# A change to a kernel

A Trainium2 kernel in raw Bass. Each change is traced through the code before it is run; then its result is given, and at the end why.

## The inputs

From the reference program:

~~~python
D_MODEL = 1024
BATCH = 1
SEQ = 256
DEPTH = 2
D_MIX = D_MODEL
HEAD_DIM = 64
RET_HEADS = 4
RET_WIDTH = RET_HEADS * HEAD_DIM
RET_CHUNK = 128
ROPE_BASE = 10000.0
NSA_HEADS = 8
NSA_KV_HEADS = 2
NSA_GROUP = NSA_HEADS // NSA_KV_HEADS
NSA_WIDTH = NSA_HEADS * HEAD_DIM
NSA_KV_WIDTH = NSA_KV_HEADS * HEAD_DIM
CMP_LEN = 32
CMP_STRIDE = 16
SEL_LEN = 64
N_SELECT = 16
WINDOW = 512
NSA_QBLOCK = 64
N_BRANCH = 3
FORCE_SCORE = 1.0e4
LRU_WIDTH = D_MIX - RET_WIDTH - NSA_WIDTH
LRU_BLOCKS = 4
LRU_BLOCK_DIM = LRU_WIDTH // LRU_BLOCKS
CONV_WIDTH = 4
LRU_C = 8.0
DEEPNORM_ALPHA = (2.0 * DEPTH) ** 0.25
DEEPNORM_BETA = (8.0 * DEPTH) ** -0.25
LN_EPS = 1e-5
IN_SIZES = (RET_WIDTH,) * 4 + (NSA_WIDTH,) + (NSA_KV_WIDTH,) * 6 + (NSA_WIDTH, NSA_HEADS * N_BRANCH, LRU_WIDTH, LRU_WIDTH)
D_IN = sum(IN_SIZES)
IN_SPLIT_POINTS = tuple(int(v) for v in np.cumsum(IN_SIZES)[:-1])
N_MIXERS = 2
DSW_GROUPS = ((128, 1), (512, 4), (2048, 16))
DSW_N_GROUPS = len(DSW_GROUPS)
def setup_inputs(seed=0):
    out = dict(first_inputs(seed))
    for name, value in second_inputs(seed + 1).items():
        if name != "x":
            out[name + "_2"] = value
    return out
def setup_inputs(seed=0):
    import zlib
    import numpy as np
    out = dict(_drawn_inputs(seed))
    spreads = {}
    factors = {'nsa_cmp_pos': 4.6,
     'lru_conv_b': 4.727,
     'lru_b_a': 8.0,
     'lru_b_x': 8.0,
     'norm_mix_2': 6.167,
     'norm_ffn_2': 3.516,
     'a_q_gain_2': 8.0,
     'a_k_gain_2': 8.0,
     'b_q_gain_2': 8.0,
     'b_k_gain_2': 8.0}
    for name, (base, spread) in spreads.items():
        noise = np.random.default_rng([zlib.crc32(name.encode()), seed]).standard_normal(out[name].shape)
        drawn = base * np.exp(spread * noise) if base else spread * noise
        out[name] = __import__('jax').numpy.asarray(drawn.astype(out[name].dtype))
    for name, factor in factors.items():
        out[name] = (out[name] * factor).astype(out[name].dtype)
    return out
~~~

## The kernel

This version passes the check below. Parts that the changes do not touch are left out, as marked.

~~~python
import math
from contextlib import ExitStack
import numpy as np
import concourse.bass as bass
from concourse import mybir
S = 256
TT = S // 128
D = 1024
KD = D // 128
HD = 64
LAYERS = 2
D_IN = 3352
# ... lines 13 to 55 left out
def build(nc, dram, out):
# ... lines 57 to 112 left out
        before = sum(d["last"] for d in BLOCKS[:b])
# ... lines 114 to 137 left out
    with ctx:
# ... lines 139 to 303 left out
        pair_hi = sem("pair_hi")
        pair_lo = sem("pair_lo")
        t_ready = sem("t_ready")
        pt_a = sem("pt_a")
        pt_d = sem("pt_d")
        o_ready = sem("o_ready")
        held_done = sem("held_done")
        lru_x = sem("lru_x")
        lru_xc = sem("lru_xc")
        lru_z = sem("lru_z")
        ret_done = sem("ret_done")
        lru_th = sem("lru_th")
        lru_nla = sem("lru_nla")
        lru_at = sem("lru_at")
        lru_v2 = sem("lru_v2")
        lru_m = sem("lru_m")
        lru_y = sem("lru_y")
        h_done = sem("h_done")
        hh_done = sem("hh_done")
        hl_done = sem("hl_done")
        qk_norm = sem("qk_norm")
        ssq_done = sem("ssq_done")
        rstd_done = sem("rstd_done")
        x_new = sem("x_new")
        out_done = sem("out_done")
        lam_abs = sem("lam_abs")
        lam_e = sem("lam_e")
        dve_step = sem("dve_step")
        small_in = sem("small_in")
        lru_in = sem("lru_in")
        gate_in = sem("gate_in")
        FOLD_BANK = [ps_mid[:, 512 * i:512 * i + 512] for i in range(5)] + [ps7]
        def bias_of(u):
            if u >= DSW_HEADS:
                return bias_T[:, S * (u % 4):S * (u % 4) + S]
            return bias_T[:, 768 * (u % 4):768 * (u % 4) + 768] if u % 4 < 2 else y[:, u % 4 - 2, 0:768]
        def folded(q, i, at):
            c0 = 1536 * (1 - q) + 256 * i + (0, 128, 1024)[at]
            step = (512, 512, 128)[at]
            return [qkv[:, :, c0 + step * j:c0 + step * j + 128] for j in range(2)], spread_columns(c0, step)
        def spread_columns(c0, step):
            v = qkv[:, 0:1, c0:c0 + 1]
            return bass.AP(v.tensor, v.offset, [v.ap[0], [step, 2], [4608, 2], [1, 128]])
        def nsa_weights(u):
            return nsa_P[:, u % 4, :] if u % 4 < 2 else y[:, u % 4 - 2, 256:640]
        def nsa_gate(i):
            return proj[:, i, COL["ng"]:COL["ng"] + 512]
        def dil_scores(e):
            return ps_mid[:, 1280 * e:1280 * e + 768], ps_mid[:, 1280 * e + 768:1280 * e + 1152]
        NEEDS = {"in0": X0, "out0": Y0, "in1": X1, "out1": Y1, "dsw": DSW_U, "dswo": DSW_Y,
                 "up0": FFN0_U, "moba": MOBA_U, "mobao": MOBA_Y, "up1": FFN1_U}
        def bank_of(a, i):
            return act_bank[i]
        def qk_block(b):
            if BLOCKS[b]["name"] == "dsw":
                i = b - FIRST["dsw"]
                return i, sq[i]
            i = (0, 1, None, 2, 3, None)[b - FIRST["moba"]]
            return 6 + i, sq[6 * (i % 2)]
        def t_bank(ph, u, g):
            return ps[u % 2] if ph == 2 else ps4
        def stage_plan(ph, p):
            return [(ps5[:, S * c:S * c + S], [0], c) for c in range(2)]
        USED_BY = ["in0", "out0", "in1", "out1", "dsw", "dswo", "up0", "moba", "mobao", "up1"]
        last_block = {}
        for b, d in enumerate(BLOCKS):
            last_block[d["name"]] = b
        def blocks(name):
            return range(FIRST[name], last_block[name] + 1)
        def free_count(b):
            return sum(d["last"] for d in BLOCKS[:b])
        BIAS_BLOCK = 0
        Y_TILES = [0, 3, 1, 2]
        Y_ORDER = [0, 1, 6, 7, 2, 3, 4, 5]
        def tiles(b, half):
            return Y_ORDER if BLOCKS[b]["use"] == "deepnorm" and half == 0 else list(range(BLOCKS[b]["kts"]))
        def stage_count(ph, p, i):
            n = len(stage_plan(ph, p))
            return STG0[ph] + n * p + n
        def split_after(b, half):
# ... lines 384 to 391 stand in the diff
        def operands(a, i):
            if i < 2 and a in (FFN0_U, FFN1_U):
                return early_acts[:, 0, 2 * i:2 * i + 2, :], early_acts[:, 1, 2 * i:2 * i + 2, :]
            return act_hi[:, 2 * i:2 * i + 2, :], act_lo[:, 2 * i:2 * i + 2, :]
        def mixed_operand(k, half):
            parts = lru_parts if k >= 6 else ret_parts if k < 2 else None
            if parts is None:
                return act_hi[:, k, 128 * half:128 * half + 128], act_lo[:, k, 128 * half:128 * half + 128]
            at = S * (k % 2) + 128 * half
            return parts[0][:, at:at + 128], parts[1][:, at:at + 128]
        def block_operand(p):
            if p < 4:
                return ((h_hi, 30, h_lo, 0), (h_hi, 31, h_lo, 1), (h_lo, 2, h_hi, 16), (h_lo, 3, h_hi, 17))[p]
            return act_hi, p, act_lo, p
        block = ctx.enter_context(nc.Block())
        @block.sync
        def _(sp):
            for c, (b, j) in enumerate(CHUNKS):
                d = BLOCKS[b]
                if c >= RAW:
                    sp.wait_ge(w_lo_done, c - RAW + 1)
                r0 = d["row0"] + 512 * j
                for c0, at, n in pieces(b):
                    src = d["w"][r0:r0 + 512, c0:c0 + n].rearrange("(k p) n -> p k n", p=128)
                    sp.dma_start(w_raw[:, c % RAW, :, at:at + n], src).then_inc(w_arrived[c % RAW], 16)
            rows = out[0].rearrange("(t p) d -> p t d", p=128)
            for half in range(2):
                sp.wait_ge(acc_free[half], free_count(NB) - 1)
            sp.dma_start(rows[:, :, 0:512], x[:, :, 0:512]).then_inc(out_done, 16)
            for half in range(2):
                sp.wait_ge(acc_free[half], free_count(NB))
                sp.dma_start(rows[:, half, 512:1024], x[:, half, 512:1024]).then_inc(out_done, 16)
            sp.wait_ge(out_done, 16 * 3)
        @block.gpsimd
        def _(pool):
            def compression_operands(l):
                if l:
                    pool.wait_ge(y_ready, 2 * l)
                    pool.wait_ge(lru_y, l)
                    pool.wait_ge(ret_done, l)
                for v in range(2):
                    pool.dma_start(cw[:, v], dram["nsa_cmp_w"][l, v].rearrange("(m q) e -> q m e", q=128)).then_inc(cw_in, 16)
                if l:
                    pool.wait_ge(x_new, TT * l)
                for v in range(2):
                    for e in range(2):
                        pool.dma_start(cmp_pos[64 * e:64 * e + 64, v, :],
                                       dram["nsa_cmp_pos"][l, v].rearrange("(m e) d -> e d m", e=2)[e]).then_inc(cw_in, 16)
                if l == 0:
                    pool.wait_ge(vec_sb, 1)
                    pool.dma_start(bias_vec[0:3, 0:8].rearrange("k h m -> h k m"), vec[0:8, 0:3, :]).then_inc(vec_out, 16)
                    pool.dma_start(bias_vec[3, 0:16], vec[0:16, 3, :]).then_inc(vec_out, 16)
                if l == 0:
                    b = FIRST[f"in{l}"] + 1
                    for half in range(2):
                        pool.wait_ge(acc_free[half], free_count(b) + 1)
                    for m in range(LAYERS):
                        for c in range(2):
                            pool.dma_start(conv_w[:, m, c], dram["lru_conv_w"][m, :, 128 * c:128 * c + 128].rearrange("k p -> p k")).then_inc(lru_in, 16)
                        for i, nm in enumerate(("lru_conv_b", "lru_b_a", "lru_b_x", "lru_lambda")):
                            pool.dma_start(lru_v[:, m, i], dram[nm][m].rearrange("(c p) -> p c", p=128)).then_inc(lru_in, 16)
                    for m in range(LAYERS):
                        for i, nm in enumerate(("lru_w_a", "lru_w_x")):
                            for n in range(4):
                                e = n % 2
                                pool.dma_start(gate_w[64 * e:64 * e + 64, m, i, n // 2, 64 * e:64 * e + 64],
                                               dram[nm][m, n]).then_inc(gate_in, 16)
            pool.dma_start(ident[:, :], dram["c_ident"]).then_inc(ident_in, 16)
            pool.memset(gate_w[:, :, :, :, :], 0.0).then_inc(gatew_zero, 1)
            pool.wait_ge(gatew_zero, 1)
            pool.memset(relb[32:33, :], 1.0).then_inc(relb_one, 1)
            pool.wait_ge(w_hi_done, 2)
            with nc.allow_non_contiguous_dma(reason="vectors of one element per partition"):
                pool.dma_start(hot[0:33], dram["c_hot"]).then_inc(hot_in, 16)
                pool.dma_start(relb[0:32, :], dram["rel_bias_2"]).then_inc(relb_in, 16)
                for dst, src in ((rope, "c_rope"), (decay, "c_decay"),
                                 (causal, "c_causal"), (cmp_mask, "c_cmp_mask"), (cmp_any, "c_cmp_any"),
                                 (head_of, "c_head_of"), (half_of, "c_half_of"), (rep, "c_rep")):
                    n = len(dst.shape)
                    pool.dma_start(dst[tuple([slice(None)] * n)], dram[src]).then_inc(consts_in, 16)
# ... lines 472 to 507 left out
        def _(pe):
# ... lines 509 to 979 left out
            def hybrid(l):
# ... lines 981 to 1007 left out
                for u in range(16):
                    ahead(AHEAD_A[u])
# ... lines 1010 to 1012 left out
                    ahead(AHEAD_B[u])
# ... lines 1014 to 1040 left out
        def _(act):
# ... lines 1042 to 1056 left out
            def take(b, half):
                d = BLOCKS[b]
                n = d["n"]
                if not d["last"] or d["use"] in ("deepnorm", "residual"):
                    return
                act.wait_ge(acc_ready, ready(b, half))
                at = bank(b, half)
                if d["name"] in ("dsw", "moba") and d["use"] == "proj":
                    act.wait_ge(rstd_done, 1 if d["name"] == "dsw" else 3)
                if d["use"] == "proj":
                    dst = proj if d["name"].startswith("in") else qkv
                    act.activation(dst[:, half, d["c0"]:d["c0"] + n], ps[at][:, 0:n], ACT.Copy,
                                   scale=1.0 if dst is proj else rstd[:, 0, half:half + 1]).then_inc(acc_free[at], 1)
                if d["use"] == "window":
                    act.activation(proj[:, half, d["c0"]:d["c0"] + 256], ps[at][:, 0:256], ACT.Copy)
                    act.activation(gate_c[:, half, :], ps[at][:, 256:280], ACT.Tanh, scale=0.5).then_inc(acc_free[at], 1)
                if d["use"] == "gate":
                    act.activation(nsa_gate(half), ps[at][:, :], ACT.Tanh, scale=0.5).then_inc(tanh_done, 1)
                if d["use"] == "qk":
                    i, squares = qk_block(b)
                    if i >= 8:
                        act.wait_ge(qk_norm, i - 1)
                    elif i == 2:
                        act.wait_ge(x_new, TT * LAYERS)
                    act.activation(qkv[:, half, d["c0"]:d["c0"] + n], ps[at][:, :], ACT.Copy)
                    act.activation(squares[:, half, :], ps[at][:, :], ACT.Square).then_inc(acc_free[at], 1)
                if d["use"] == "lru":
                    act.activation(lru_T[:, 2 * half:2 * half + 2, :].rearrange("p c n -> p (c n)"), ps[at][:, :], ACT.Copy).then_inc(acc_free[at], 1)
                if d["use"] == "relu2":
                    l = int(d["name"][-1])
                    g = HIDDEN0[l] + 2 * (b - FIRST[d["name"]]) + half
                    if g >= 2:
                        act.wait_ge(h_done, g - 1)
                    act.activation(y[:, 0, 512 * (g % 2):512 * (g % 2) + 512], ps[at][:, :], ACT.Relu).then_inc(acc_free[at], 1)
# ... lines 1091 to 1121 left out
            def splits(b, half):
                for c in split_after(b, half):
                    split_hi(c)
# ... lines 1125 to 1282 left out
                        softmax(7)
                splits(f + 8, 1)
                dil_high(3)
            def pair_high(p):
                act.wait_ge(pair_ps, 4 + p + 1)
                if p == 4:
                    act.wait_ge(acc_ready, 2 * last_block["moba"] + 2)
                hi, at, _, _ = block_operand(p)
                act.activation(hi[:, at, :], pair_bank[p % 2][:, 0:S], ACT.Copy).then_inc(pair_hi, 1)
            def block_attention():
                f = FIRST["moba"]
                after_half(f + 2, 0)
                units(3, MOBA_HEADS, start="stage")
                take(f + 2, 1)
                units(3, MOBA_HEADS, start="both")
                units(3, MOBA_HEADS, start="next")
                splits(f + 2, 1)
                take(f + 3, 0)
                def hook7():
                    take(f + 5, 0)
                    splits(f + 4, 1)
                units(3, MOBA_HEADS, {0: lambda: splits(f + 3, 0), 1: lambda: splits(f + 3, 1), 2: lambda: splits(f + 4, 0), 3: lambda: take(f + 4, 0), 4: lambda: splits(f + 4, 1), 6: lambda: splits(f + 5, 0), 8: lambda: take(f + 5, 0), 9: lambda: splits(f + 5, 1)},
                      front={1: lambda: take(f + 3, 1), 4: lambda: take(f + 4, 1), 9: lambda: take(f + 5, 1)})
                pair_high(7)
            def nsa_transposed(l, c):
                act.wait_ge(stg_ps, STG0[l] + c + 1)
                at, k = ((0, 2), None, (4, 2), None, (8, 2))[c]
                act.activation(nT[:, at:at + k, :].rearrange("p c n -> p (c n)"), nsa_bank[c][:, 0:S * k], ACT.Copy,
                               scale=HD ** -0.5 if c == 0 else 1.0).then_inc(stg_a, 1)
            def lru_exponentials():
                act.wait_ge(lam_abs, 1)
                act.activation(lam_exp[:, :], lam_exp[:, :], ACT.Exp, scale=-1.0).then_inc(lam_e, 1)
            def hybrid(l):
                gemms(f"in{l}", 2)
                b = FIRST[f"in{l}"] + 2
                splits(b, 0)
                act.wait_ge(vec_out, 32)
                nsa_transposed(l, 0)
                take(b, 0)
                take(b, 1)
                nsa_transposed(l, 2)
                nsa_transposed(l, 4)
                splits(b, 1)
                units(l, 16, start="both")
                units(l, 16, start="second pair")
                def retention_gate():
                    for half in range(2):
                        act.wait_ge(acc_free[half], free_count(b + 4))
                    act.activation(y[:, :, 0:256], proj[:, :, COL["rg"]:COL["rg"] + 256], ACT.Tanh, scale=0.5).then_inc(tanh_done, 1)
                def hook1():
                    take(b + 1, 0)
                    take(b + 1, 1)
                def hook4():
                    act.wait_ge(cmp_l, l + 1)
                    act.activation(cmp_L, cmp_L, ACT.Exp).then_inc(cmp_p, 1)
                    take(b + 2, 0)
                def hook5():
                    take(b + 2, 1)
                def hook6():
                    act.wait_ge(cmp_t, l + 1)
                    act.activation(cmp_PT, ps7[:, 0:256], ACT.Copy).then_inc(cmp_pt, 1)
                    splits(b + 2, 1)
                    if l == 0:
                        lru_exponentials()
                def hook7():
                    lru_gates(l)
                def front8():
                    act.wait_ge(o_ready, 2 * l + 1)
                    act.activation(held, ps6[:, :], ACT.Copy).then_inc(held_done, 1)
                def hook8():
                    take(b + 3, 0)
                    act.wait_ge(stg_ps, STG0[l] + 7)
                    act.activation(ret_T[:, 0:2, :].rearrange("p c n -> p (c n)"), ps7[:, :], ACT.Copy).then_inc(stg_a, 1)
                    splits(b + 3, 0)
                def hook9():
                    lru_decay(l)
                    take(b + 3, 1)
                def hook11():
                    lru_root(l)
                    retention_gate()
# ... lines 1363 to 1377 stand in the diff
                    act.wait_ge(at_ps, TRANS0[(Y0, Y1)[l]] + 1)
                    act.activation(ret_parts[0], ps7[:, :], ACT.Copy).then_inc(at_hi, 1)
                else:
                    act.wait_ge(y_ready, 2 * l + i)
                    act.wait_ge(acc_ready, 2 * last_block[f"in{l}"] + 2)
                    act.activation(act_hi[:, 2 * i:2 * i + 2, :].rearrange("p k n -> p (k n)"), nsa_gate(i - 1), ACT.Copy).then_inc(at_hi, 1)
            ret_squares = tmp_tok[:, 512:1024]
            lru_gate_out = y[:, :, 768:1024]
            def lru_gates(l):
                act.wait_ge(lru_z, l + 1)
                for i in range(2):
                    for c in range(2):
                        act.activation(lru_w[:, 1 + i, c, :], (ps7, ps5)[i][:, S * c:S * c + S], ACT.Tanh,
                                       bias=lru_hb[:, l, i, c:c + 1], scale=0.5)
                act.activation(lru_gate_out, lru_T[:, 2:4, :], ACT.Tanh, scale=0.5).then_inc(lru_th, 1)
            def lru_decay(l):
                act.wait_ge(lru_nla, l + 1)
                nla = lru_w[:, 1, :, :].rearrange("p c n -> p (c n)")
                act.activation(lru_w[:, 0, :, :].rearrange("p c n -> p (c n)"), nla, ACT.Exp, scale=-1.0)
                act.activation(lru_w[:, 3, :, :].rearrange("p c n -> p (c n)"), nla, ACT.Tanh).then_inc(lru_at, 1)
            def lru_root(l):
                act.wait_ge(lru_v2, l + 1)
                v2 = lru_w[:, 3, :, :].rearrange("p c n -> p (c n)")
                act.activation(v2, v2, ACT.Sqrt).then_inc(lru_m, 1)
            def lru_operand(l):
                act.wait_ge(lru_y, l + 1)
                act.activation(lru_parts[0], lru_w[:, 1, :, :].rearrange("p c n -> p (c n)"), ACT.Copy).then_inc(at_hi, 1)
            def square_sums(i):
                if i:
                    for half in range(2):
                        act.wait_ge(acc_free[half], free_count(FIRST[("", "up0", "moba", "up1")[i]]))
                for t in range(TT):
                    if i == 0:
                        act.wait_ge(x_new, TT * (LAYERS - 1) + t + 1)
                    ins = act.activation(y[:, t, :], x[:, t, :], ACT.Square, accum_out=rms_sum[:, t:t + 1])
                ins.then_inc(ssq_done, 1)
                if i % 2:
                    act.wait_ge(ssq_done, i + 1)
            for c in range(2):
                act.dma_start(x[:, :, 512 * c:512 * c + 512],
                              dram["x"][0, :, 512 * c:512 * c + 512].rearrange("(t p) d -> p t d", p=128)).then_inc(x_in[c], 16)
            acts_hi(X0, KD, chunks=(0, 1))
            split_hi(0)
            acts_hi(X0, KD, chunks=(2, 3))
            for c in range(1, RING - 1):
                split_hi(c)
            for l in range(LAYERS):
                hybrid(l)
                for t in range(TT):
                    splits(FIRST[f"out{l}"] + t, 0)
                    splits(FIRST[f"out{l}"] + t, 1)
                    if t:
                        take(FIRST[("in1", "dsw")[l]], 0)
                    normalized_scaled(l, t)
            gemms("dsw", 6, begin=lambda: square_sums(0))
            dilated()
            gemms("dswo", also={(1, 0): lambda: acts_hi(FFN0_U, KD, 2, (0, 1), False)})
            gemms("up0", also={(0, 0): lambda: residual_rest(FFN0_U, 2, 1)})
            gemms("down0", also={(7, 0): lambda: acts_hi(MOBA_U, KD, 1, (0, 1), False)})
            gemms("moba", 2, also={(0, 0): lambda: residual_rest(MOBA_U, 1, 2)})
            block_attention()
            gemms("mobao", also={(1, 0): lambda: acts_hi(FFN1_U, KD, 3, (0, 1), False)})
            gemms("up1", also={(0, 0): lambda: residual_rest(FFN1_U, 3, 3)})
            gemms("down1")
        @block.vector
        def _(dve):
            steps = [0]
            def done(ins):
                steps[0] += 1
                ins.then_inc(dve_step, 1)
                dve.wait_ge(dve_step, steps[0])
            def spread(ap, dims):
                return bass.AP(ap.tensor, ap.offset, [ap.ap[0], *[list(d) for d in dims]])
            def split_lo(c):
                b, j = CHUNKS[c]
                n = BLOCKS[b]["n"]
                dve.wait_ge(w_hi_done, c + 1)
                hi = w_hi[:, c % RING, :, 0:n]
                lo = w_lo[:, c % RING, :, 0:n]
                dve.tensor_tensor(lo, w_raw[:, c % RAW, :, 0:n], hi.bitcast(F), ALU.subtract).then_inc(w_lo_done, 1)
# ... lines 1458 to 1483 left out
            def take(b, half):
                d = BLOCKS[b]
                n = d["n"]
                if not d["last"]:
                    return
                at = bank(b, half)
                if d["use"] in ("deepnorm", "residual"):
                    dve.wait_ge(acc_ready, ready(b, half))
                    r = x[:, half, d["c0"]:d["c0"] + n]
                    if d["use"] == "deepnorm":
                        dve.scalar_tensor_tensor(out=r, in0=r, scalar=ALPHA, in1=ps[at][:, 0:n],
                                                 op0=ALU.mult, op1=ALU.add).then_inc(acc_free[at], 1)
                    else:
                        w = rstd[:, 1, half:half + 1] if d["name"].startswith("down") else 1.0
                        dve.scalar_tensor_tensor(out=r, in0=ps[at][:, 0:n], scalar=w, in1=r,
                                                 op0=ALU.mult, op1=ALU.add).then_inc(acc_free[at], 1)
                if d["use"] == "gate":
                    dve.wait_ge(tanh_done, 3 * int(d["name"][-1]) + half + 2)
                    dve.scalar_tensor_tensor(out=nsa_gate(half), in0=nsa_gate(half), scalar=1.0, in1=ps[at][:, :],
                                             op0=ALU.add, op1=ALU.mult).then_inc(acc_free[at], 1)
                if d["name"] == "moba" and d["use"] == "qk" and half == 1:
                    key = b - 1 in (FIRST["moba"], FIRST["moba"] + 3)
                    for t in range(TT):
                        dve.wait_ge(acc_free[bank(b, t)], freed(b, t))
                    done(dve.tensor_reduce(out=block_st[:, 5, 16 * key:16 * key + 16],
                                           in_=qk_block(b)[1].rearrange("p t (h d) -> p (t h) d", d=HD), axis=AX, op=ALU.add))
                    if key:
                        block_roots()
                        if b == FIRST["moba"] + 1:
                            block_norms(b)
                elif d["use"] == "qk" and half == 1:
                    for t in range(TT):
                        dve.wait_ge(acc_free[bank(b, t)], freed(b, t))
                    done(dve.tensor_reduce(out=st[:, 5, 0:16], in_=qk_block(b)[1].rearrange("p t (h d) -> p (t h) d", d=HD), axis=AX, op=ALU.add))
                    heads = [spread(rstd[:, i, 0:1], [(1, 2), (0, 8)]) for i in range(2)]
                    done(dve.tensor_tensor(st[:, 5, 0:16], st[:, 5, 0:16], heads[1], ALU.mult))
                    rsqrt(st[:, 5, 0:16], 1.0 / HD, 1e-6, st[:, 6, 0:16])
                    done(dve.tensor_tensor(st[:, 6, 0:16], st[:, 6, 0:16], heads[0], ALU.mult))
                    v = qkv[:, :, d["c0"]:d["c0"] + 512].rearrange("p t (h d) -> p t h d", d=HD)
                    dve.tensor_tensor(v, v, spread(st[:, 6, 0:1], [(8, 2), (1, 8), (0, HD)]), ALU.mult).then_inc(qk_norm, 1)
                if d["use"] == "relu2":
                    l = int(d["name"][-1])
                    g = HIDDEN0[l] + 2 * (b - FIRST[d["name"]]) + half
                    dve.wait_ge(acc_free[at], freed(b, half))
                    r = y[:, 0, 512 * (g % 2):512 * (g % 2) + 512]
                    dve.tensor_tensor(y[:, 1, 512 * (g % 2):512 * (g % 2) + 512], r, r, ALU.mult).then_inc(h_done, 1)
# ... lines 1530 to 1577 left out
            def splits(b, half):
                for c in split_after(b, half):
                    split_lo(c)
# ... lines 1581 to 1733 left out
            def gated_output(l, i):
                dve.wait_ge(acc_free[i], freed(FIRST[f"in{l}"] + 6, i))
                if i:
                    dve.wait_ge(o_ready, 2 * l + 2)
                else:
                    dve.wait_ge(held_done, l + 1)
                dve.tensor_tensor(nsa_gate(i), ps6 if i else held, nsa_gate(i), ALU.mult).then_inc(y_ready, 1)
# ... lines 1741 to 1871 left out
                    for e in range(2):
                        r = slice(64 * e, 64 * e + 64)
                        ins = dve.tensor_tensor(
                            spread(blk[r, v, 0, 0:1], [(32, 16), (16, 2), (1, N_CMP)]),
                            spread(nT[r, 4 + 2 * v, e:e + 1], [(2, 16), (S, 2), (16, N_CMP)]),
                            spread(cmp_pos[r, v, 0:1], [(1, 16), (0, 2), (0, N_CMP)]), ALU.add)
                    ins.then_inc(cmp_blk, 1)
            def compressed_rows(l):
                dve.wait_ge(cmp_raw, l + 1)
                dve.tensor_copy(k_c2[0:32], spread(ps7[0:32, 0:1], [(0, 2), (1, HD)]))
                dve.tensor_copy(v_c[0:32], ps7[0:32, 64:128]).then_inc(cmp_tok, 1)
            def compressed_operands(l):
                dve.wait_ge(cmp_kv, l + 1)
                dve.tensor_tensor(k_bd, spread(ps7[:, 0:1], [(16, 2), (0, 2), (1, 16)]),
                                  spread(half_of[:, 0:1], [(0, 2), (1, 2), (0, 16)]), ALU.mult)
                dve.tensor_tensor(v_bd, spread(ps7[:, 64:65], [(0, 8), (1, HD)]),
                                  spread(head_of[:, 0:1], [(1, 8), (0, HD)]), ALU.mult).then_inc(cmp_kv_used, 1)
            def compressed_logits(l):
                dve.wait_ge(cmp_s, l + 1)
                lv = cmp_L.rearrange("p (t h n) -> p t h n", t=2, h=8)
                rows = cmp_L.rearrange("p (r n) -> p r n", n=16)
                done(dve.tensor_tensor(lv, ps7[:, 0:256].rearrange("p (t h n) -> p t h n", t=2, h=8),
                                       spread(cmp_mask[:, 0, 0:1], [(16, 2), (0, 8), (1, 16)]), ALU.add))
                done(dve.tensor_reduce(out=st[:, 0, 0:16], in_=rows, axis=AX, op=ALU.max))
                dve.tensor_tensor(rows, rows, spread(st[:, 0, 0:1], [(1, 16), (0, 16)]), ALU.subtract).then_inc(cmp_l, 1)
            def compressed_weights(l):
                rows = cmp_L.rearrange("p (r n) -> p r n", n=16)
                dve.wait_ge(cmp_p, l + 1)
                done(dve.tensor_reduce(out=st[:, 1, 0:16], in_=rows, axis=AX, op=ALU.add))
                done(dve.reciprocal(st[:, 2, 0:16], st[:, 1, 0:16]))
                co = cmp_w[:, 0:16].rearrange("p (t h) -> p t h", t=2)
                done(dve.tensor_tensor(co, st[:, 2, 0:16].rearrange("p (t h) -> p t h", t=2),
                                       spread(gate_c[:, 0, 0:1], [(24, 2), (3, 8)]), ALU.mult))
                done(dve.tensor_tensor(co, co, spread(cmp_any[:, 0:1], [(1, 2), (0, 8)]), ALU.mult))
                dve.tensor_tensor(rows, rows, spread(cmp_w[:, 0:1], [(1, 16), (0, 16)]), ALU.mult).then_inc(cmp_weighted, 1)
            def hybrid(l):
                gemms(f"in{l}", 2, begin=(lambda: scale_residual(0)) if l else None)
                b = FIRST[f"in{l}"] + 2
                splits(b, 0)
                dve.wait_ge(vec_out, 32)
                dve.wait_ge(consts_in, 16 * 8)
                nsa_transposed(l, (1, 3))
                for half in range(2):
                    dve.wait_ge(acc_free[half], free_count(b + 1))
                done(dve.tensor_scalar(gate_c[:, :, :], gate_c[:, :, :], 1.0, 0.25, ALU.add, ALU.mult))
                splits(b, 1)
                nsa_transposed(l, (5,))
                units(l, 16, start="both")
                compression_rows(l)
                units(l, 16, start="second pair")
                def hook2():
                    compressed_operands(l)
                    splits(b + 1, 1)
                def hook3():
                    compressed_logits(l)
                    lru_conv(l, 0)
                def hook5():
                    compressed_weights(l)
                    lru_conv(l, 1)
                def hook6():
                    for half in range(2):
                        dve.wait_ge(acc_free[half], free_count(b + 3))
                    rotate()
                    if l == 0:
                        lru_params()
                def hook8():
                    lru_gate(l)
                    dve.wait_ge(stg_ps, STG0[l] + 8)
                    dve.tensor_copy(ret_T[:, 2:4, :].rearrange("p c n -> p (c n)"), ps5[:, :]).then_inc(stg_d, 1)
                def hook9():
                    splits(b + 3, 0)
                    decay_scores(l, 0)
                    decay_scores(l, 1)
                def hook10():
                    lru_square(l)
                    decay_scores(l, 2)
                    decay_scores(l, 3)
                    centred_values(l)
                def hook11():
                    splits(b + 3, 1)
# ... lines 1952 to 1966 stand in the diff
                if l == 0:
                    gain_products()
            def mixed_lo(l, i):
                a = (Y0, Y1)[l]
                dve.wait_ge(at_hi, ACT0[a] + Y_TILES.index(i) + 1)
                if i == 0:
                    dve.tensor_tensor(ret_parts[1], ps7[:, :], ret_parts[0].bitcast(F), ALU.subtract).then_inc(at_lo, 1)
                else:
                    dve.tensor_tensor(act_lo[:, 2 * i:2 * i + 2, :].rearrange("p k n -> p (k n)"), nsa_gate(i - 1),
                                      act_hi[:, 2 * i:2 * i + 2, :].rearrange("p k n -> p (k n)").bitcast(F), ALU.subtract).then_inc(at_lo, 1)
            lru_gate_out = y[:, :, 768:1024]
            flat_lru = [lru_w[:, i].rearrange("p c n -> p (c n)") for i in range(4)]
            def lru_conv(l, c):
                dve.wait_ge(acc_free[0], free_count(FIRST[f"in{l}"] + 3) + 1)
                if l == 0:
                    dve.wait_ge(lru_in, 16 * 6 * LAYERS)
                xc = lru_w[:, 0]
                w = conv_w[:, l, c]
                xv = lru_T[:, c, :]
                done(dve.tensor_scalar(xc[:, c, :], xv, w[:, 3:4], lru_v[:, l, 0, c:c + 1], ALU.mult, ALU.add))
                for s in (1, 2, 3):
                    ins = dve.scalar_tensor_tensor(out=xc[:, c, s:S], in0=xv[:, 0:S - s], scalar=w[:, 3 - s:4 - s],
                                                   in1=xc[:, c, s:S], op0=ALU.mult, op1=ALU.add)
                    if s < 3:
                        done(ins)
                ins.then_inc(lru_xc, 1)
            def lru_gate(l):
                dve.wait_ge(lru_th, l + 1)
                xc, th_r, ti = flat_lru[0], lru_w[:, 1], flat_lru[2]
                dve.scalar_tensor_tensor(out=ti, in0=ti, scalar=1.0, in1=xc, op0=ALU.add, op1=ALU.mult)
                for c in range(2):
                    ins = dve.tensor_scalar(th_r[:, c, :], th_r[:, c, :], 1.0, lru_sp[:, 2 * l + c:2 * l + c + 1], ALU.add, ALU.mult)
                ins.then_inc(lru_nla, 1)
                done(dve.scalar_tensor_tensor(out=lru_gate_out, in0=lru_gate_out, scalar=1.0, in1=lru_T[:, 2:4, :], op0=ALU.add, op1=ALU.mult))
            def lru_square(l):
                a, rf, tf = flat_lru[0], flat_lru[1], flat_lru[3]
                dve.wait_ge(lru_at, l + 1)
                done(dve.tensor_tensor(rf, a, a, ALU.mult))
                dve.scalar_tensor_tensor(out=tf, in0=rf, scalar=1.0, in1=tf, op0=ALU.add, op1=ALU.mult).then_inc(lru_v2, 1)
            def lru_scan(l, c):
                a, res, t = lru_w[:, 0], lru_w[:, 1], lru_w[:, 3]
                if c == 0:
                    dve.wait_ge(lru_m, l + 1)
                    done(dve.scalar_tensor_tensor(out=flat_lru[3], in0=flat_lru[3], scalar=0.5, in1=flat_lru[2], op0=ALU.mult, op1=ALU.mult))
                done(dve.tensor_tensor_scan(res[:, c, :], a[:, c, :], t[:, c, :], 0.0, ALU.mult, ALU.add))
                if c == 1:
                    dve.scalar_tensor_tensor(out=res, in0=res, scalar=0.5, in1=lru_gate_out, op0=ALU.mult, op1=ALU.mult).then_inc(lru_y, 1)
            def lru_operand(l):
                dve.wait_ge(at_hi, ACT0[2 * l + 1] + 2)
                dve.wait_ge(lru_y, l + 1)
                dve.tensor_tensor(lru_parts[1], flat_lru[1], lru_parts[0].bitcast(F), ALU.subtract).then_inc(at_lo, 1)
            def deepnorm(l, t, c):
                b = FIRST[f"out{l}"] + c
                take(b, t)
                dve.wait_ge(acc_free[c], freed(b, t))
                done(dve.bn_stats(bn[:, t, 6 * c:6 * c + 6], x[:, t, 512 * c:512 * c + 512]))
            def layer_norm(l):
                b = FIRST[f"out{l}"]
                dve.wait_ge(ln_in, 64 * (l + 1))
                if l:
                    dve.tensor_tensor(ln_fs, ln_f, spread(norm_g[:, 0, 0:1], [(0, 2), (1, KD)]), ALU.mult).then_inc(ln_fs_done, 1)
                deepnorm(l, 0, 0)
                deepnorm(l, 0, 1)
                normalize(l, 0)
                splits(b, 0)
                deepnorm(l, 1, 0)
                splits(b, 1)
                normalized_split(l, 0)
                deepnorm(l, 1, 1)
                splits(b + 1, 0)
                normalize(l, 1)
                splits(b + 1, 1)
                normalized_split(l, 1)
                if l:
                    scale_residual(l)
            def normalize(l, t):
                done(dve.bn_aggr(mv[:, t, :], bn[:, t, :]))
                rsqrt_column(mv[:, t, 1:2], 1e-5, st[:, 1, t:t + 1])
                dve.tensor_scalar(x[:, t, :], x[:, t, :], mv[:, t, 0:1], st[:, 1, t:t + 1],
                                  ALU.subtract, ALU.mult).then_inc(ln_norm, 1)
# ... lines 2047 to 2095 left out
~~~

## The check

Each version is built for the chip and then run in the instruction-level simulator with its race detector on. The run must end, and the outputs must be finite and agree with the reference within bounds. A version can fail by a data race, a semaphore race, a deadlock, NaN or inf, wrong values, a read of memory that it has not written, or a refusal by the build. The simulator fills memory that was never written with NaN and refuses most reads of bytes that still belong to an earlier tile.

## Change 1, to the kernel above

~~~diff
--- before.py
+++ after.py
@@ -384,8 +384,8 @@
             c = CHUNK0[b + 1] - 1 if half else CHUNK0[b]
             return [c + RING] if c + RING < len(CHUNKS) and (half or BLOCKS[b]["kts"] == 8) else []
         HIDDEN0 = {0: 0, 1: 16}
-        AHEAD_A = [2, 1] + [1, 1] * 6 + [0, 0]
-        AHEAD_B = [3, 0] + [3, 3] * 6 + [0, 2]
+        AHEAD_A = [2, 1] + [1, 1] * 7
+        AHEAD_B = [3, 0] + [3, 3] * 4 + [2, 2] * 2 + [1, 1]
         BLOCK_STAGED = {0: 2, 2: 3, 5: 4, 6: 5, 8: 6, 10: 7}
         BLOCK_A = [3, 2, 3, 3, 1, 1, 2, 1, 1, 0, 0, 1, 0, 1, 0, 0]
         BLOCK_B = [3, 4, 3, 3, 2, 2, 2, 2, 2, 1, 1, 0, 1, 0, 1, 0]
@@ -1363,15 +1363,15 @@
                     act.wait_ge(ro_ps, l + 1)
                     act.activation(ret_squares, ps7[:, :], ACT.Square).then_inc(ro_squares, 1)
                 def hook14():
-                    take(b + 4, 0)
                     mixed_hi(l, 0)
                     lru_operand(l)
-                    take(b + 4, 1)
-                    splits(b + 4, 1)
                 units(l, 16, {0: lambda: splits(b + 1, 0), 1: hook1, 2: lambda: splits(b + 1, 1), 3: lambda: splits(b + 2, 0), 4: hook4, 5: hook5,
                               6: hook6, 7: hook7, 8: hook8, 9: hook9, 10: lambda: splits(b + 3, 1), 11: hook11,
                               12: lambda: splits(b + 4, 0), 14: hook14}, front={8: front8})
+                take(b + 4, 0)
+                take(b + 4, 1)
                 mixed_hi(l, 1)
+                splits(b + 4, 1)
                 mixed_hi(l, 2)
             def mixed_hi(l, i):
                 if i == 0:
@@ -1952,15 +1952,15 @@
                     lru_scan(l, 0)
                     lru_scan(l, 1)
                 def hook14():
-                    take(b + 4, 0)
                     mixed_lo(l, 0)
                     lru_operand(l)
-                    gated_output(l, 0)
                 units(l, 16, {0: lambda: splits(b + 1, 0), 1: lambda: compressed_rows(l), 2: hook2, 3: hook3, 4: lambda: splits(b + 2, 0),
                               5: hook5, 6: hook6, 7: lambda: splits(b + 2, 1), 8: hook8, 9: hook9,
                               10: hook10, 11: hook11, 12: lambda: retention_norm(l), 13: lambda: splits(b + 4, 0), 14: hook14})
+                take(b + 4, 0)
+                gated_output(l, 0)
+                take(b + 4, 1)
                 mixed_lo(l, 1)
-                take(b + 4, 1)
                 gated_output(l, 1)
                 mixed_lo(l, 2)
                 splits(b + 4, 1)
~~~

### Trace

1. The diff in order.
 - `AHEAD_A` and `AHEAD_B`: counts of projection steps that the tensor engine takes around each of 16 units in `hybrid(l)`.
 - Scalar engine: `take(b + 4, 0)`, `take(b + 4, 1)` and `splits(b + 4, 1)` leave hook14. Both takes go after the loop, and the split goes after `mixed_hi(l, 1)`. Touched: banks 0 and 1, `tanh_done`, `proj` column `ng`, and one slot of `w_hi`.
 - Vector engine: `take(b + 4, 0)` and `gated_output(l, 0)` leave hook14 for the place after the loop, and `take(b + 4, 1)` moves ahead of `mixed_lo(l, 1)`. Touched: `acc_free`, `y_ready`, `held`.

2. Lengths and totals. New A is 2 + 14 = 16 entries, and new B is 2 + 8 + 4 + 2 = 16, so `AHEAD_A[u]` and `AHEAD_B[u]` stay in range for `range(16)`. Old sums are 15 + 41 = 56. New sums are 17 + 37 = 54. Running totals:
 - Old: u0 5, u1 6, u9 38, u10 42, u11 46, u12 50, u13 54, u14 54, u15 56.
 - New: u0 5, u1 6, u9 38, u10 41, u11 44, u12 47, u13 50, u14 52, u15 54.
 Up to u9 nothing differs, since each unit from 2 to 9 still takes 1 + 3.

3. What do the numbers mean for blocks? With 8 tiles and two halves a block has 16 steps. The old hook14 takes both halves of b+4, and the old total stands at 54 from u13 through u14. If b+4 ends at step 54, then b+3 ends at 38, b+2 at 22 and b+1 at 6. The hooks agree: both halves of b+1 are taken in hook1 (u1 total 6), `take(b + 2, 1)` in hook5 (u5 total 22), and `take(b + 3, 1)` in hook9 (u9 total 38). The body of `ahead` is left out, so this mapping is inferred, but it fits every hook. Under it the new table ends the input projection exactly at u15. The two dropped steps lie beyond it, probably in the output projection. How those are resumed is in lines left out.

4. Does an engine now wait inside the loop for a step not yet reached? The old hook14 takes needed step 54. In the new table that step comes at u15, so leaving them in hook14 would have risked a cycle with unit 15. Both engines now take after `units(...)` has returned, and the tensor engine can reach 54 without those takes. Banks 0 and 1 were freed for b+4 by the takes of b+3 in hooks 8 and 9.

5. The remaining in-loop reference to b+4 is `splits(b + 4, 0)`: scalar hook 12, vector hook 13. It refills the ring slot of chunk `CHUNK0[b+4]`, which must have been consumed. With halves outermost the last use is step 39 + 8 + 3 = 50, reached at u13's B, one unit after hook 12. Is one unit of lead too much? For b+2 the same use is step 18, reached at u4's B (14 + 1 + 3), while `splits(b + 2, 0)` stands in scalar hook3. That is the same distance of one unit. If chunks are outermost, the last use is step 46, reached in u12 (44 → 47). Neither layout asks for more lead than hook3 already asks, although the body of `units` that fixes the lead is unseen. `splits(b + 3, 1)` in hooks 10 and 11 needs 38, reached at u9 in both versions.

6. `retention_gate` in hook11 waits `free_count(b + 4)`, the frees of blocks before b+4. Those come from hooks 8 and 9 and do not involve the moved takes.

7. Semaphore order on `tanh_done`. Per layer, `retention_gate` gives the first increment, then the halves of the gate. `dve.wait_ge(tanh_done, 3 * int(d["name"][-1]) + half + 2)` wants 2 and 3 for l=0, and 5 and 6 for l=1. The scalar engine still issues gate, half 0, half 1, so every value has the same meaning.

8. Order on `at_hi`. `Y_TILES = [0, 3, 1, 2]` asks for mixed 0, the recurrent operand, mixed 1, mixed 2. New scalar order: hook14 gives the first two, the tail gives the last two. The order is unchanged. `mixed_lo(l, 1)` waits `ACT0[a] + 3`, met by `mixed_hi(l, 1)`.

9. Is there a cycle in the tail? Scalar: tanh 0, tanh 1, mixed_hi 1, split, mixed_hi 2. Vector: take 0, output 0, take 1, mixed_lo 1, output 1, mixed_lo 2, split.
 - Tanh 0 and 1 need only `acc_ready`.
 - Vector take 0 needs tanh 0. Output 0 needs `held_done`, given in front8, and `acc_free[0]`. It gives `y_ready` 2l+1.
 - `mixed_hi(l, 1)` waits for that and for `acc_ready` of the last block. It does not need vector take 1.
 - Output 1 waits `o_ready` 2l+2, which follows unit 15. `mixed_hi(l, 2)` then waits `y_ready` 2l+2.
 The chain ends.

10. The later split. `splits(b + 4, 1)` prepares the last input chunk + RING, a chunk of later work. It now follows `mixed_hi(l, 1)`, whose waits are filled by input steps and vector output 0. None of these needs the refilled slot. The vector partner comes after `mixed_lo(l, 2)`, which needs `mixed_hi(l, 2)`; that one follows the scalar split without waiting for the vector one. Chunk order remains increasing.

11. Are operands overwritten while the projection still reads them? `mixed_hi(l, 0)` now runs with block b+4 unfinished and has no wait on its last `acc_ready`. It writes `ret_parts[0]`, and `lru_operand` writes `lru_parts[0]`. In the old order both followed `take(b+4, 0)`, which proves half 0 done and not half 1. `mixed_operand` keeps the parts apart from `act_hi`, indexing them at `S * (k % 2)`, but their allocation is left out. Writes into `act_hi` come only in `mixed_hi(l, 1)` and later, behind `acc_wait` on `2 * last_block + 2`. Correction of the name: that wait is on `acc_ready`.

12. Read after write on the vector engine. The Trainium skill (VectorE: DVE Perf Modes) says that the drain does not make a same-engine read after write safe. `take(b + 4, 0)` writes `nsa_gate(0)` and increments its bank's `acc_free`. `gated_output` begins with `dve.wait_ge(acc_free[i], freed(FIRST[f"in{l}"] + 6, i))`, and FIRST+6 is b+4. That closes half 0, now adjacent. Half 1 has `mixed_lo(l, 1)` between and the same wait.

13. Longer life of `held`. It is written in front8 and now read after unit 15. Its storage is left out; a reuse within unit 14's or 15's work cannot be seen. `ps6` for i=1 is read after `o_ready` 2l+2 as before. Bank 0 holds the finished gate sums longer, and the score and staging banks printed (`ps4`, `ps5`, `ps_mid`, `ps6`, `ps7`) lie apart from `ps[0]` and `ps[1]`. Output blocks reuse banks 0 and 1, and their guard on the tensor engine is in left-out lines.

14. Later consumers. `compression_operands(1)` waits `y_ready` 2, which still means both halves of layer 0. No new instruction, shape or operand appears, so the build has nothing new to refuse.

15. Weighing. The counts and the moved takes match each other: steps end at 54 in u15, and the takes stand after the loop. The riskiest new access is the vector read of `nsa_gate(0)` directly after its write, closed by the `acc_free` wait in `gated_output`. The remaining doubt lies in the slot wait of `splits(b + 4, 0)`, which would be a deadlock if the lead were too short, and in the unseen storage of `held` and the parts. The forecast is a pass.

Verdict before the run: it passes the check (chance of passing: 79 in 100).

### Result

The version passed the check. It also gave the right result on a Trainium2 chip.

## Why change 1 passed

A near version deadlocked:

~~~text
DeadlockException: Deadlock detected!
simulate(): machine quiescent with 12 timeline(s) still parked — deadlock:
  Core 0: ACT waits for PE, PE waits for ACT.
  Core 0: ACT is stuck at I-6529 (Activation, kernel.py:1068): acc_ready (Sem106) is 10 and must be >= 11. PE I-1096 (Matmult, kernel.py:552) would add 1, but comes 10 instructions after I-1086, where PE is stuck; 127 more instructions would add to it.
  Core 0: PE is stuck at I-1086 (EventSemaphore, just before kernel.py:684): stg_a (Sem138) is 3 and must be >= 4. ACT I-6531 (Activation, kernel.py:1355) would add 1, but comes 1 instruction after I-6529, where ACT is stuck; 12 more instructions would add to it.
[cut]
~~~

From that version to this one:

~~~diff
--- before.py
+++ after.py
@@ -386,5 +386,5 @@
         HIDDEN0 = {0: 0, 1: 16}
         AHEAD_A = [2, 1] + [1, 1] * 7
-        AHEAD_B = [3, 0] + [3, 2] * 6 + [2, 2]
+        AHEAD_B = [3, 0] + [3, 3] * 4 + [2, 2] * 2 + [1, 1]
         BLOCK_STAGED = {0: 2, 2: 3, 5: 4, 6: 5, 8: 6, 10: 7}
         BLOCK_A = [3, 2, 3, 3, 1, 1, 2, 1, 1, 0, 0, 1, 0, 1, 0, 0]
@@ -1364,13 +1364,13 @@
                     act.activation(ret_squares, ps7[:, :], ACT.Square).then_inc(ro_squares, 1)
                 def hook14():
-                    take(b + 4, 0)
                     mixed_hi(l, 0)
                     lru_operand(l)
-                    take(b + 4, 1)
-                    splits(b + 4, 1)
                 units(l, 16, {0: lambda: splits(b + 1, 0), 1: hook1, 2: lambda: splits(b + 1, 1), 3: lambda: splits(b + 2, 0), 4: hook4, 5: hook5,
                               6: hook6, 7: hook7, 8: hook8, 9: hook9, 10: lambda: splits(b + 3, 1), 11: hook11,
                               12: lambda: splits(b + 4, 0), 14: hook14}, front={8: front8})
+                take(b + 4, 0)
+                take(b + 4, 1)
                 mixed_hi(l, 1)
+                splits(b + 4, 1)
                 mixed_hi(l, 2)
             def mixed_hi(l, i):
@@ -1953,13 +1953,13 @@
                     lru_scan(l, 1)
                 def hook14():
-                    take(b + 4, 0)
                     mixed_lo(l, 0)
                     lru_operand(l)
-                    gated_output(l, 0)
                 units(l, 16, {0: lambda: splits(b + 1, 0), 1: lambda: compressed_rows(l), 2: hook2, 3: hook3, 4: lambda: splits(b + 2, 0),
                               5: hook5, 6: hook6, 7: lambda: splits(b + 2, 1), 8: hook8, 9: hook9,
                               10: hook10, 11: hook11, 12: lambda: retention_norm(l), 13: lambda: splits(b + 4, 0), 14: hook14})
+                take(b + 4, 0)
+                gated_output(l, 0)
+                take(b + 4, 1)
                 mixed_lo(l, 1)
-                take(b + 4, 1)
                 gated_output(l, 1)
                 mixed_lo(l, 2)
~~~

The easiest place to break was hook8 in layer 0. The scalar engine runs `take(b + 3, 0)` there before the `ret_T` copy that increments `stg_a`. That take needs `acc_ready` 11, the first half of input block 5, which is step 34 with chunks outermost. The tensor engine must reach it before its wait for `stg_a` 4.

In the near version `[3, 2] * 6` brings the total to 31 after u8, and u9's A makes 32. The message shows the cycle: ACT I-6529 sees `acc_ready` 10 and needs 11. The increment in PE I-1096 comes 10 instructions after I-1086, where PE needs `stg_a` 4. ACT I-6531, which would give it, stands behind I-6529.

`AHEAD_B = [3, 0] + [3, 3] * 4 + [2, 2] * 2 + [1, 1]` gives 34 after u8, as the passing kernel did. The slower pace begins only at u10. It leaves steps 53 and 54 for u15, and for that the b+4 takes now stand after the loop. Whether the new table would pass with the takes left in hook14 is not run. The deciding rule, that an in-order stream must issue an increment before its own blocking wait if that wait depends on it, comes from the code and the message. The body of `ahead` is not printed, so the step mapping is inferred; with chunks outermost the message agrees with it.

The trace in hindsight. The forecast was right. Step 2 decided it: the totals match the passing table through u9, so u8 stays at 34, and step 4 put the later takes behind u15. The trace did not single out hook8, where `take(b + 3, 0)` precedes the `stg_a` increment; step 2 covers it only through equality of the totals. Step 15 ranked the `nsa_gate(0)` read as riskiest, but the near run shows that pacing was. Steps 3 and 5 rested on an inferred mapping of steps, and steps 11 and 13 on unprinted storage. The simulator pass settles the slot lead, the storage of `held` and the parts, and the two displaced steps for the checker; the chip run adds one correct result.

To carry over. When projection steps are spread anew over attention units, sum the steps reached before each tensor-engine wait. Compare the sum with every `take` that the other engine issues ahead of the increment for that wait.
